# A change to a kernel

A Trainium2 kernel in Tile. Each change is traced through the code before it is run; then its result is given, and at the end why.

## The inputs

From the reference program:

~~~python
D_MODEL = 1024
BATCH = 1
SEQ = 512
DEPTH = 1
GRID_W = 64
HEAD_DIM = 64
N_Q_HEADS = 8
N_KV_HEADS = 2
GQA_GROUP = N_Q_HEADS // N_KV_HEADS
ATTN_W = N_Q_HEADS * HEAD_DIM
KV_W = N_KV_HEADS * HEAD_DIM
Q_BLOCK = 128
ROPE_THETA = 10000.0
SSD_HEAD_DIM = 64
SSD_HEADS = 8
SSD_W = SSD_HEADS * SSD_HEAD_DIM
SSD_GROUPS = 2
HEADS_PER_GROUP = SSD_HEADS // SSD_GROUPS
D_STATE = 64
D_CONV = 7
CONV_CH = SSD_W + 2 * SSD_GROUPS * D_STATE
CHUNK = 128
SPLIT_SIZES = (ATTN_W, KV_W, KV_W, SSD_W, CONV_CH, 2 * SSD_HEADS, 2 * D_MODEL)
IN_PROJ = sum(SPLIT_SIZES)
N_EXPERT_GROUPS = 4
EXPERTS_PER_GROUP = 4
N_EXPERTS = N_EXPERT_GROUPS * EXPERTS_PER_GROUP
TOP_K_IN_GROUP = 2
D_EXPERT = 512
EPS = 1e-6
kernel_name = "hybrid_gqa_ssd_hiermoe_block"
_drawn_inputs = setup_inputs
def setup_inputs(seed: int = 0) -> dict:
    key = jax.random.key(seed)
    ks = jax.random.split(key, 24)
    f32 = jnp.float32
    L = DEPTH
    def nrm(k, shape, fan_in):
        return jax.random.normal(k, shape, f32) * (fan_in ** -0.5)
    def gain(k, shape):
        return 1.0 + 0.02 * jax.random.normal(k, shape, f32)
    dt0 = jnp.exp(jax.random.uniform(ks[9], (L, 2, SSD_HEADS), f32, math.log(1e-3), math.log(1e-1)))
    dt_bias = dt0 + jnp.log(-jnp.expm1(-dt0))
    return {
        "x": jax.random.normal(ks[0], (BATCH, SEQ, D_MODEL), f32),
        "norm_mix_w": gain(ks[1], (L, D_MODEL)),
        "w_in": nrm(ks[2], (L, D_MODEL, IN_PROJ), D_MODEL),
        "b_gate": 0.02 * jax.random.normal(ks[3], (L, 2 * D_MODEL), f32),
        "q_norm_w": gain(ks[4], (L, HEAD_DIM)),
        "k_norm_w": gain(ks[5], (L, HEAD_DIM)),
        "w_attn_o": nrm(ks[6], (L, ATTN_W, D_MODEL), ATTN_W),
        "conv_w": nrm(ks[7], (L, D_CONV, CONV_CH), D_CONV),
        "conv_b": 0.02 * jax.random.normal(ks[8], (L, CONV_CH), f32),
        "dt_bias": dt_bias,
        "a_log": jnp.log(jax.random.uniform(ks[10], (L, 2, SSD_HEADS), f32, 1.0, 16.0)),
        "d_skip": 1.0 + 0.1 * jax.random.normal(ks[11], (L, SSD_HEADS), f32),
        "ssd_norm_w": gain(ks[12], (L, SSD_W)),
        "w_ssd_o": nrm(ks[13], (L, SSD_W, D_MODEL), SSD_W),
        "w_out": nrm(ks[14], (L, D_MODEL, D_MODEL), D_MODEL),
        "norm_ffn_w": gain(ks[15], (L, D_MODEL)),
        "w_router_group": nrm(ks[16], (L, D_MODEL, N_EXPERT_GROUPS), D_MODEL),
        "b_router_group": 0.01 * jax.random.normal(ks[17], (L, N_EXPERT_GROUPS), f32),
        "w_router_expert": nrm(ks[18], (L, D_MODEL, N_EXPERTS), D_MODEL),
        "b_router_expert": 0.01 * jax.random.normal(ks[19], (L, N_EXPERTS), f32),
        "w1": nrm(ks[20], (L, N_EXPERTS, D_MODEL, D_EXPERT), D_MODEL),
        "w3": nrm(ks[21], (L, N_EXPERTS, D_MODEL, D_EXPERT), D_MODEL),
        "w2": nrm(ks[22], (L, N_EXPERTS, D_EXPERT, D_MODEL), D_EXPERT),
    }
def setup_inputs(seed=0):
    import zlib
    import numpy as np
    out = dict(_drawn_inputs(seed))
    spreads = {}
    factors = {'b_gate': 4.849,
     'q_norm_w': 8.0,
     'k_norm_w': 8.0,
     'norm_ffn_w': 2.86,
     'b_router_group': 4.088,
     'b_router_expert': 8.0}
    for name, (base, spread) in spreads.items():
        noise = np.random.default_rng([zlib.crc32(name.encode()), seed]).standard_normal(out[name].shape)
        drawn = base * np.exp(spread * noise) if base else spread * noise
        out[name] = __import__('jax').numpy.asarray(drawn.astype(out[name].dtype))
    for name, factor in factors.items():
        out[name] = (out[name] * factor).astype(out[name].dtype)
    return out
~~~

## The kernel

This version passes the check below. Parts that the changes do not touch are left out, as marked.

~~~python
import math
from contextlib import ExitStack
import numpy as np
import concourse.bass as bass
import concourse.tile as tile
from concourse import mybir
from concourse._compat import with_exitstack
F32 = mybir.dt.float32
F32R = mybir.dt.float32r
BF16 = mybir.dt.bfloat16
I32 = mybir.dt.int32
AF = mybir.ActivationFunctionType
ALU = mybir.AluOpType
AX = mybir.AxisListType
PSUM = bass.MemoryType.PSUM
P = 128
S = 512
D = 1024
NT = S // P
KD = D // P
NH = 8
HD = 64
NE = 16
DE = 512
EPS = 1e-6
C_ID, C_TF, C_TB, C_TS, C_IO = 0, 128, 256, 384, 512
C_TOK = 640
C_TC = 644
C_COS = 652
C_SIN = C_COS + 256
C_N = C_SIN + 256
NB_RAW, NB_WHL = 3, 2
NA8, NA4, NA2 = 4, 8, 9
NE4, NE4B, NE4C = 16, 8, 1
NG, AHEAD = 3,2
HP = 100000
SK = (1, 2, 3, 4, 5, 6, 2)
SB = 3
ORD = "z0 z1 x4 x5 z2 x0 x1 z3 x2 x3"
P_A = (10, 3, 3, 2, 2, 2, 4, 2)
SPL = 2
F_C = 4
F_D = 4
F_E = 1.5
PSB = {"mm": 2, "sc": 3, "tp": 2, "ac": 1}
CAP, OVF = 96, 104
R_CW, R_CB, R_BG, R_SN, R_NF, R_N = 32, 74, 80, 96, 100, 108
def constants():
    c = np.zeros((P, C_N), np.float32)
    p = np.arange(P)
    c[:, C_ID:C_ID + P] = np.eye(P)
    c[:, C_TF:C_TF + P] = p[:, None] <= p[None, :]
    c[:, C_TB:C_TB + P] = p[:, None] >= p[None, :]
    c[:, C_TS:C_TS + P] = p[:, None] < p[None, :]
    c[:, C_IO:C_IO + P] = p[None, :]
    for t in range(NT):
        c[:, C_TOK + t] = t * P + p
        c[:, C_TC + 2 * t] = p
        c[:, C_TC + 2 * t + 1] = t * P
    tok = np.arange(S)
    half = HD // 2
    inv = (np.float32(10000.0) ** (-np.arange(0, half, 2, dtype=np.float32) / np.float32(half))).astype(np.float32)
    ang_r = (tok // 64).astype(np.float32)[:, None] * inv[None, :]
    ang_c = (tok % 64).astype(np.float32)[:, None] * inv[None, :]
    cos = np.concatenate([np.cos(ang_r)] * 2 + [np.cos(ang_c)] * 2, axis=1)
    sin = np.concatenate([-np.sin(ang_r), np.sin(ang_r), -np.sin(ang_c), np.sin(ang_c)], axis=1)
    c[:, C_COS:C_COS + 256] = cos.reshape(NT, P, HD).transpose(1, 0, 2).reshape(P, 256)
    c[:, C_SIN:C_SIN + 256] = sin.reshape(NT, P, HD).transpose(1, 0, 2).reshape(P, 256)
    return c
@with_exitstack
def tile_block(ctx: ExitStack, tc: tile.TileContext, x, norm_mix_w, w_in, b_gate, q_norm_w, k_norm_w,
               w_attn_o, conv_w, conv_b, dt_bias, a_log, d_skip, ssd_norm_w, w_ssd_o, w_out,
               norm_ffn_w, w_router_group, b_router_group, w_router_expert, b_router_expert,
               w1, w3, w2, consts, out):
    nc = tc.nc
    V, A, T, G = nc.vector, nc.scalar, nc.tensor, nc.gpsimd
    x, out = x[0], out[0]
    ctx.enter_context(tc.manual_schedule(engines={nc.sync.engine}))
    cp = ctx.enter_context(tc.tile_pool(name="cp", bufs=1))
    tiny = ctx.enter_context(tc.tile_pool(name="tiny", bufs=2))
    rawp = ctx.enter_context(tc.tile_pool(name="rawp", bufs=NB_RAW))
    whl = ctx.enter_context(tc.tile_pool(name="whl", bufs=NB_WHL))
    psp = ctx.enter_context(tc.tile_pool(name="psp", bufs=2, space=PSUM))
    h2_d = tc.dram_tile([S, D], F32, name="h2_d")
    at_d = tc.dram_tile([64, P], F32, name="at_d")
    tab_d = tc.dram_tile([NE, P, 2 * NT], F32, name="tab_d")
    def bank(tag, nm):
        return psp.tile([P, 512], F32, tag=tag, name=nm, bufs=PSB[tag])
    def pool(name, side=None):
        st = ExitStack()
        p = st.enter_context(tc.tile_pool(name=name, bufs=1, side=side, reuse_waits="tile"))
        return p, st
    def alloc(pl_, tag, kb, bufs):
        def f(nm, dt=F32, pat=None, **kw):
            t_ = pl_.tile([P, kb * 256], dt, tag=tag, name=nm, bufs=bufs)
            return t_.rearrange(pat, **kw) if pat else t_
        return f
    def rsqrt(y, v, n, nm, tmp=None):
        if tmp is None:
            t = tiny.tile([P, n], I32, tag="rq_t%d" % n, name=nm + "_t")
            a = tiny.tile([P, n], F32, tag="rq_a%d" % n, name=nm + "_a")
        else:
            t, a = tmp
        V.tensor_scalar(t, v.bitcast(I32), 1, None, op0=ALU.logical_shift_right)
        V.tensor_scalar(y.bitcast(I32), t, -1, 0x5F3759DF, op0=ALU.mult, op1=ALU.add)
        for _ in range(3):
            V.tensor_tensor(a, y, y, op=ALU.mult)
            V.scalar_tensor_tensor(a, a, -0.5, v, op0=ALU.mult, op1=ALU.mult)
            V.scalar_tensor_tensor(y, a, 1.5, y, op0=ALU.add, op1=ALU.mult)
    def split(hi, lo, src):
        A.activation(hi, src, AF.Copy)
        V.tensor_tensor(lo, src, hi.bitcast(F32), op=ALU.subtract)
    wpools, wcount = [whl], [0]
    r4 = alloc(rawp, "raw", 4, NB_RAW)
    def hl_pair(nm):
        wp = wpools[wcount[0] % len(wpools)]
        wcount[0] += 1
        return [wp.tile([P, 1024], F32R, tag=x_, name=nm + "_" + x_) for x_ in ("hi", "lo")]
    def wsplit(raw, k, n, nm, after=None):
        hi, lo = [t_[:, :k * n].rearrange("p (k n) -> p k n", k=k) for t_ in hl_pair(nm)]
        if after:
            with tc.issue_after(after[0].ins):
                A.activation(hi, raw, AF.Copy)
            with tc.issue_after(after[1].ins):
                V.tensor_tensor(lo, raw, hi.bitcast(F32), op=ALU.subtract)
        else:
            with tc.high_priority(HP):
                split(hi, lo, raw)
        return hi, lo
    def piece(k, n, nm, parts):
        raw = rawp.tile([P, 1024], F32, tag="raw", name=nm + "_r")[:, :k * n].rearrange("p (k n) -> p k n", k=k)
        for (a, b, s) in parts:
            nc.sync.dma_start(raw[:, :, a:b], s)
        return wsplit(raw, k, n, nm)
    def mm3(ps, lh, ll, rh, rl, first, last):
        T.matmul(ps, lhsT=lh, rhs=rh, start=first, stop=False)
        T.matmul(ps, lhsT=lh, rhs=rl, start=False, stop=False)
        T.matmul(ps, lhsT=ll, rhs=rh, start=False, stop=last)
# ... lines 139 to 146 left out
    def a2(nm, dt=F32, pat=None, **kw):
        t_ = ap1.tile([P, 520], dt, tag="a2", name=nm, bufs=NA2)[:, 0:512]
        return t_.rearrange(pat, **kw) if pat else t_
    b2, b4 = a2, a4
    xp2 = [a8("x%d" % i, F32, "p (t d) -> p t d", t=2) for i in range(2)]
# ... lines 152 to 156 left out
    def load_x(t):
        xt = xp2[t // 2][:, t % 2, :]
        nc.sync.dma_start(xt, x[t * P:(t + 1) * P, :])
        xts.append(xt)
    KV_K = (0, 3, 6, 8)
# ... lines 162 to 169 left out
    cst = cp.tile([P, C_COS], F32, name="cst")
# ... lines 171 to 175 left out
    identr = cp.tile([P, P], F32R, name="identr")
    ones = cp.tile([P, P], F32, name="ones")
    G.memset(ones, 1.0)
    rows = cp.tile([P, P], F32, name="rows")
    G.memset(rows, 0.0)
    pc = cp.tile([P, R_N], F32, name="pc")
    prm = cp.tile([P, 180], F32, name="prm")
    for a, b, s in ((0, 16, dt_bias), (16, 32, a_log), (32, 96, q_norm_w), (96, 160, k_norm_w),
                    (160, 164, b_router_group), (164, 180, b_router_expert)):
        s = s[0] if len(s.shape) == 2 else s[0].rearrange("a b -> (a b)")
        G.dma_start(prm[:, a:b], s.partition_broadcast(P))
    wr = cp.tile([P, KD, 20], F32, name="wr")
# ... lines 188 to 192 left out
    qkr = [qp.tile([P, 640], F32, tag="qk", name="qk%d" % t, bufs=4) for t in range(NT)]
    v_s = qp.tile([P, NT, 2, P], F32R, tag="v_s", name="v_s")
    dtr = cp.tile([P, NT, 16], F32, name="dtr")
    kvw, qw = [], []
    def tok_weights():
        for k0, k1, raw in zip(KV_K[:-1], KV_K[1:], kvraw):
            n = (k1 - k0) * 272
            pair = hl_pair("kv%d" % k0) if k1 < KD else [kvl[:, 0:n], kvl[:, n:2 * n]]
            pair = [t_[:, :n].rearrange("p (k n) -> p k n", n=272) for t_ in pair]
            split(pair[0], pair[1], raw)
            kvw.extend([(pair[0][:, k, :], pair[1][:, k, :]) for k in range(k1 - k0)])
        qw[:] = [[g8("qw%s%d" % (x_, i), F32R, "p (k n) -> p k n", k=4) for x_ in "hl"] for i in range(2)]
        for k0 in range(0, KD, 2):
            raw = r4("q_r%d" % k0, F32, "p (k n) -> p k n", k=2)
            nc.sync.dma_start(raw, w_in_v[:, k0:k0 + 2, 0:512])
            if k0 in (2, 6):
                load_x(2 if k0 == 2 else 3)
            kk = k0 % 4
            split(qw[k0 // 4][0][:, kk:kk + 2, :], qw[k0 // 4][1][:, kk:kk + 2, :], raw)
    def tok_proj(t):
        bk = bank("sc", "kv_b%d" % t)
        ts_ = slice(t * P, (t + 1) * P)
        for k in range(KD):
# ... lines 216 to 227 left out
    ss1 = cp.tile([P, NT], F32, name="ss1")
    rs1 = cp.tile([P, NT], F32, name="rs1")
    def norm1(t):
# ... lines 231 to 235 left out
        for kb in range(2):
            pt = bank("tp", "ptx%d_%d" % (t, kb))
            for j in range(4):
                T.transpose(pt[:, j * P:(j + 1) * P], xts[t][:, (kb * 4 + j) * P:(kb * 4 + j + 1) * P], ident)
            split(hTh[kb][:, :, t * P:(t + 1) * P], hTl[kb][:, :, t * P:(t + 1) * P],
                  pt.rearrange("p (k s) -> p k s", k=4))
        return a_, v_
    ssq = cp.tile([P, NT, 10], F32, name="ssq")
    rsq = cp.tile([P, NT, 10], F32, name="rsq")
    def qk_norm(t):
# ... lines 246 to 252 left out
        V.tensor_tensor(qv, qv, rsq[:, t, :].unsqueeze(2).to_broadcast([P, 10, HD]), op=ALU.mult)
        for j, (a, n) in enumerate(((0, 8), (8, 2))):
            src = qv[:, a:a + n, :].rearrange("p h (e b c) -> p h e b c", e=2, b=2)
            dst = t1.rearrange("p (h e b c) -> p h e b c", e=2, b=2, c=16)[:, a:a + n]
# ... lines 257 to 262 left out
        V.tensor_tensor(qkr[t], qkr[t], t1, op=ALU.add)
    _, v_h = norm1(0)
    with tc.issue_after(v_h.ins):
        tok_weights()
        wsw = cp.tile([P, 2, HD], F32, name="wsw")
        for j in range(2):
            w_ = prm[:, 32 + 64 * j:96 + 64 * j]
            for b in range(2):
                V.tensor_copy(wsw[:, j, :].rearrange("p (a b c) -> p a b c", a=2, b=2)[:, :, b, :],
                              w_.rearrange("p (a b c) -> p a b c", a=2, b=2)[:, :, 1 - b, :])
        cs_t = b4("cs_t")[:, 0:512]
        G.dma_start(cs_t, consts[:, C_COS:C_COS + 512])
        wc = b2("wc", F32, "p (j t d) -> p j t d", j=2, t=NT)
        ws = b2("ws", F32, "p (j t d) -> p j t d", j=2, t=NT)
        for j in range(2):
            w_ = prm[:, 32 + 64 * j:96 + 64 * j]
            sc = 1.0 / math.sqrt(HD) if j == 0 else 1.0
            for src, base, dst in ((w_, 0, wc), (wsw[:, j, :], 256, ws)):
                V.scalar_tensor_tensor(dst[:, j], cs_t[:, base:base + 256].rearrange("p (t d) -> p t d", t=NT), sc,
                                       src.unsqueeze(1).to_broadcast([P, NT, HD]), op0=ALU.mult, op1=ALU.mult)
    norm1(1)
    tok_proj(0)
    norm1(2)
    qk_norm(0)
    tok_proj(1)
    a_sq, v_h = norm1(3)
    qk_norm(1)
    tok_proj(2)
    qk_norm(2)
    tok_proj(3)
    qk_norm(3)
    dsk = cp.tile([4, 2], F32, name="dsk")
    nc.sync.dma_start(dsk, d_skip[0].rearrange("(m h) -> m h", h=2))
    nc.sync.dma_start(rows[R_CW:R_CW + 42, :], conv_w[0].rearrange("j (m p) -> (j m) p", p=P))
    nc.sync.dma_start(rows[R_CB:R_CB + 6, :], conv_b[0].rearrange("(m p) -> m p", p=P))
    nc.sync.dma_start(rows[R_BG:R_BG + 16, :], b_gate[0].rearrange("(m p) -> m p", p=P))
    nc.sync.dma_start(rows[R_NF:R_NF + 8, :], norm_ffn_w[0].rearrange("(m p) -> m p", p=P))
    nc.sync.dma_start(rows[R_SN:R_SN + 4, :], ssd_norm_w[0].rearrange("(m p) -> m p", p=P))
    V.tensor_copy(rows[0:4, :].rearrange("p (h q) -> p h q", h=2), dsk.unsqueeze(2).to_broadcast([4, 2, 64]))
    pst = bank("tp", "pst")
    T.transpose(pst[:, :P], rows, ident)
    after_h = ExitStack()
    after_h.enter_context(tc.issue_after(v_h.ins))
    V.tensor_copy(pc, pst[:, :R_N])
    V.tensor_copy(identr, ident)
    rc = cp.tile([P, NT, NE, 5], BF16, name="rc")
    V.tensor_copy(rc[:, :, :, 0:2],
                  cst[:, C_TC:C_TC + 8].rearrange("p (t j) -> p t j", j=2).unsqueeze(2).to_broadcast([P, NT, NE, 2]))
    tkd = cp.tile([P, NT], F32, name="tkd")
    V.tensor_scalar(tkd, cst[:, C_TOK:C_TOK + NT], float(1 - S), None, op0=ALU.add)
    onb = cp.tile([P, P], BF16, name="onb")
    tsb = cp.tile([P, P], BF16, name="tsb")
    V.memset(onb, 1.0)
    V.tensor_copy(tsb, cst[:, C_TS:C_TS + P])
    after_h.close()
    aexp = cp.tile([P, 16], F32, name="aexp")
    with tc.issue_after(a_sq.ins):
        A.activation(aexp, prm[:, 16:32], AF.Exp)
    order = ExitStack()
    order.enter_context(tc.manual_schedule(engines={T.engine, A.engine, V.engine}))
    xT = a8("xT", F32, K4, k=4)
    BC = a4("BC", F32, "p (k s) -> p k s", k=2)
    x_tok = a8("x_tok", F32, K4, k=4)
    B_tok = a2("B_tok", F32, "p (c n) -> p c n", c=NT)
    Cd = a4("Cd", F32, "p (g s) -> p g s", g=2)
    zs = g8("zs", F32, K4, k=4)
    gat = []
    def xc(m):
        return xT[:, m, :] if m < 4 else BC[:, m - 4, :]
    later, clock = [], [0.0, 0]
    def defer(n, f):
        later.append((clock[1] + n, f))
    def ev_x(m, bk):
        u_ = ap1.tile([P, 520], F32, tag="a2", name="up%d" % m, bufs=NA2)
        def head():
            V.memset(u_[:, 0:3], 0.0)
            V.memset(u_[:, S + 3:S + 6], 0.0)
            A.activation(u_[:, 3:S + 3], bk, AF.Copy)
            A.activation(xc(m), u_[:, 0:S], AF.Identity,
                         scale=pc[:, R_CW + m:R_CW + m + 1], bias=pc[:, R_CB + m:R_CB + m + 1])
        def taps(q0, q1):
            for q in range(q0, q1):
                i = R_CW + q * 6 + m
                V.scalar_tensor_tensor(xc(m), u_[:, q:q + S], pc[:, i:i + 1], xc(m), op0=ALU.mult, op1=ALU.add)
        defer(1, head)
        defer(3, lambda: taps(1, 4))
        defer(6, lambda: taps(4, 7))
        defer(10, lambda: A.activation(xc(m), xc(m), AF.Silu))
        def tok():
            pt = bank("tp", "pxt%d" % m)
            for c in range(NT):
                T.transpose(pt[:, c * P:(c + 1) * P], xc(m)[:, c * P:(c + 1) * P], ident)
            dst = B_tok if m == 4 else x_tok[:, :, m * P:(m + 1) * P]
            defer(1, lambda: A.activation(dst, pt.rearrange("p (c n) -> p c n", c=NT), AF.Copy))
        def cd():
            for g in range(2):
                for hf in range(2):
                    A.activation(Cd[hf * 64:(hf + 1) * 64, g, :], BC[g * 64:(g + 1) * 64, 1, :], AF.Copy)
        defer(12, cd if m == 5 else tok)
    def ev_z(m, bk):
        defer(1, lambda: A.activation(zs[:, m, :], bk, AF.Silu))
    def ev_g(m, bk):
        if m % 4 == 0:
            gat.append(g8("gat%d" % (m // 4), F32, K4, k=4))
        g_ = gat[m // 4]
        defer(1, lambda: A.activation(g_[:, m % 4, :], bk, AF.Identity, bias=pc[:, R_BG + m:R_BG + m + 1]))
    chunks = [(c_[0], int(c_[1:])) for c_ in ORD.split()]
    chunks += [("g", m) for m in range(16) if ("g", m) not in chunks]
    base = {"x": (1280, ev_x), "z": (768, ev_z), "g": (2064, ev_g)}
    craw, csplit = {}, {}
    def chunk_load(i):
        if i < len(chunks):
            kind, m = chunks[i]
            c0 = base[kind][0] + m * P
            craw[i] = r4("wc_r%d" % i, F32, "p (k n) -> p k n", k=KD)
            nc.sync.dma_start(craw[i], w_in_v[:, :, c0:c0 + P])
    def chunk_split(i):
        if i < len(chunks):
            hi, lo = [t_.rearrange("p (k n) -> p k n", k=KD) for t_ in hl_pair("wc%d" % i)]
            raw = craw.pop(i)
            csplit[i] = hi, lo
            A.activation(hi, raw, AF.Copy)
            defer(1, lambda: V.tensor_tensor(lo, raw, hi.bitcast(F32), op=ALU.subtract))
            defer(1, lambda: chunk_load(i + NB_RAW))
    def stream():
        for i, (kind, m) in enumerate(chunks):
            wh, wl = csplit.pop(i)
            bk = bank("mm", "%s_b%d" % (kind, m))
            for k in range(KD):
                mm3(bk, wh[:, k, :], wl[:, k, :], hTh[k // 4][:, k % 4, :], hTl[k // 4][:, k % 4, :],
                    k == 0, k == KD - 1)
                if k == SPL:
                    chunk_split(i + 1)
                if k == KD - 1:
                    base[kind][1](m, bk)
                yield
    units = stream()
    def tick():
        clock[1] += 1
        for r_ in sorted([r_ for r_ in later if r_[0] <= clock[1]], key=lambda r_: r_[0]):
            later.remove(r_)
            r_[1]()
    def fill(n):
        clock[0] += n
        while clock[0] >= 1:
            clock[0] -= 1
            next(units, None)
            tick()
    for i in range(NB_RAW):
        chunk_load(i)
    chunk_split(0)
    tick()
    fill(P_A[0])
    def pair_split(dst, src):
        A.activation(dst[:, :, 0, :], src, AF.Copy)
        V.tensor_tensor(dst[:, :, 1, :], src, dst[:, :, 0, :].bitcast(F32), op=ALU.subtract)
    def head_t(tiles, j, nm):
        pt = psp.tile([P, 512], F32R, tag="tp", name=nm)
        for t in range(NT):
            T.transpose(pt[:, t * P:(t + 1) * P], tiles[t][:, j, :, :].rearrange("p a d -> p (a d)"), identr)
        return pt.bitcast(F32)
    def t64(nm, f=NT * 16):
        return cp.tile([P, f], F32, name=nm)
    dt, da, An, wend, etot = [t64(n).rearrange("p (c d h) -> p c d h", c=NT, d=2)
                              for n in ("dt", "da", "An", "wend", "etot")]
    def fl(ap):
        return ap.rearrange("p c d h -> p (c d h)")
    dr2 = dtr.rearrange("p c d -> p (c d)")
    sf = a2("sf")
    u, r, s_, z_, pl = [sf[:, i * 64:(i + 1) * 64] for i in range(5)]
    V.scalar_tensor_tensor(u, dr2, -1.0, dr2, op0=ALU.mult, op1=ALU.min)
    A.activation(u, u, AF.Exp)
    fill(P_A[1])
    V.tensor_scalar(r, u, 2.0, None, op0=ALU.add)
    V.reciprocal(r, r)
    V.tensor_tensor(s_, u, r, op=ALU.mult)
    V.tensor_tensor(z_, s_, s_, op=ALU.mult)
    V.tensor_scalar(pl, z_, 1.0 / 17, None, op0=ALU.mult)
    for n in (15, 13, 11, 9, 7, 5, 3):
        V.scalar_tensor_tensor(pl, pl, 1.0 / n, z_, op0=ALU.add, op1=ALU.mult)
    V.scalar_tensor_tensor(pl, pl, 1.0, s_, op0=ALU.add, op1=ALU.mult)
    V.tensor_scalar(u, dr2, 0.0, None, op0=ALU.max)
    V.scalar_tensor_tensor(fl(dt), pl, 2.0, u, op0=ALU.mult, op1=ALU.add)
    V.scalar_tensor_tensor(da.rearrange("p c d h -> p c (d h)"), dt.rearrange("p c d h -> p c (d h)"), -1.0,
                           aexp.unsqueeze(1).to_broadcast([P, NT, 16]), op0=ALU.mult, op1=ALU.mult)
    fill(P_A[2])
    pa = bank("sc", "pa")
    T.matmul(pa[:, 0:32], lhsT=trif, rhs=da[:, :, 0, :], start=True, stop=True)
    T.matmul(pa[:, 32:64], lhsT=trib, rhs=da[:, :, 1, :], start=True, stop=True)
    T.matmul(pa[:, 64:128], lhsT=ones, rhs=fl(da), start=True, stop=True)
    fill(P_A[3])
    for d in range(2):
        V.tensor_copy(An[:, :, d, :], pa[:, d * 32:(d + 1) * 32].rearrange("p (c h) -> p c h", h=8))
    V.tensor_tensor(fl(wend), pa[:, 64:128], fl(An), op=ALU.subtract)
    A.activation(fl(etot), pa[:, 64:128], AF.Exp)
    A.activation(wend, wend, AF.Exp)
    fill(P_A[4])
    V.tensor_tensor(wend, wend, dt, op=ALU.mult)
    pat = bank("sc", "pat")
    T.transpose(pat[:64, :P], fl(An), ident)
    fill(P_A[5])
    at_s = cp.tile([64, P], F32, name="at_s")
    V.tensor_copy(at_s, pat[:64, :P])
    G.dma_start(at_d, at_s)
    ksh = b4("ksh", F32R, "p (g s) -> p g s", g=2)
    ksl = b4("ksl", F32R, "p (g s) -> p g s", g=2)
    kd = []
    for t in range(NT):
        k_ = b2("kd%d" % t, F32R, "p (g j a d) -> p g j a d", g=2, j=2, a=2)
        src = qkr[t][:, 512:640].rearrange("p (g d) -> p g d", g=2)
        for a_ in range(2):
            A.activation(k_[:, :, 0, a_, :], src, AF.Copy)
        for a_ in range(2):
            V.tensor_tensor(k_[:, :, 1, a_, :], src, k_[:, :, 0, 0, :].bitcast(F32), op=ALU.subtract)
        kd.append(k_.rearrange("p g j a d -> p (g j) a d"))
        fill(P_A[6])
    for g in range(2):
        for j_, dst in enumerate((ksh, ksl)):
            ph = head_t(kd, 2 * g + j_, "pk%d_%d" % (g, j_))
            fill(P_A[7])
            A.activation(dst[:, g, :], ph, AF.Copy)
    fill(8 * max(i for i, c_ in enumerate(chunks) if c_[0] == "x") + 22 - clock[1])
    St = a8("St", F32, K4, k=4)
    Sa = a8("Sa", F32, K4, k=4)
    xws = {}
    def state_in(c):
        xw = a4("xw%d" % c, F32, "p (d h q) -> p d h q", d=2, h=8)
        for d in range(2):
            V.tensor_tensor(xw[:, d], x_tok[:, c, :].rearrange("p (h q) -> p h q", q=64),
                            wend[:, c, d, :].unsqueeze(2).to_broadcast([P, 8, 64]), op=ALU.mult)
        xws[c] = xw
    def state(c):
        xw = xws.pop(c)
        for g in range(2):
            st = bank("sc", "st%d_%d" % (c, g))
            for d in range(2):
                T.matmul(st[d * 64:(d + 1) * 64, :256], lhsT=B_tok[:, c, g * 64:(g + 1) * 64],
                         rhs=xw[:, d, g * 4:g * 4 + 4, :].rearrange("p h q -> p (h q)"), start=True, stop=True)
            A.activation(St[:, c, g * 256:(g + 1) * 256], st[:, :256], AF.Copy)
    def carry(i):
        d, cur = i
        nxt = cur + 1 - 2 * d
        sl = slice(d * 64, d * 64 + 64)
        if cur == (0, 3)[d]:
            V.memset(Sa[sl, cur, :], 0.0)
            V.tensor_copy(Sa[sl, nxt, :], St[sl, cur, :])
        else:
            V.tensor_tensor(Sa[sl, nxt, :].rearrange("p (h q) -> p h q", q=64),
                            Sa[sl, cur, :].rearrange("p (h q) -> p h q", q=64),
                            etot[sl, cur, d, :].unsqueeze(2).to_broadcast([64, 8, 64]), op=ALU.mult)
            V.tensor_tensor(Sa[sl, nxt, :], Sa[sl, nxt, :], St[sl, cur, :], op=ALU.add)
    yT = g8("yT", F32, K4, k=4)
    ssd, pys = {}, {}
    def parts(u):
        c, g = divmod(u, 2)
        return c, g, "%d_%d" % (c, g), slice(c * P, (c + 1) * P)
    def ssd_load(u):
        c, g, un, cs = parts(u)
        Ab = a4("Ab" + un, F32, "p (d h i) -> p d h i", d=2, h=4)
        for d in range(2):
            r0 = c * 16 + d * 8 + g * 4
            G.dma_start(Ab[:, d].rearrange("p h i -> p (h i)"),
                        at_d[r0:r0 + 4, :].rearrange("r i -> (r i)").partition_broadcast(P))
        Eb = a2("Eb" + un)
        for d in range(2):
            r0 = c * 16 + d * 8 + g * 4
            G.dma_start(Eb[d * 64:(d + 1) * 64, :],
                        at_d[r0:r0 + 4, :].rearrange("r i -> (r i)").partition_broadcast(64))
        ssd[u] = Ab, Eb.rearrange("p (h i) -> p h i", h=4)
    def ssd_decay(u):
        c, g, un, cs = parts(u)
        gs_ = slice(g * 64, (g + 1) * 64)
        Ab, E2 = ssd[u]
        pcb = bank("sc", "pcb" + un)
        T.matmul(pcb[:, :P], lhsT=BC[gs_, 0, cs], rhs=BC[gs_, 1, cs], start=True, stop=True)
        seg = a4("seg" + un, F32, "p (d h i) -> p d h i", d=2, h=4)
        for d in range(2):
            for hh in range(4):
                A.activation(seg[:, d, hh, :], Ab[:, d, hh, :], AF.Relu,
                             bias=An[:, c, d, g * 4 + hh:g * 4 + hh + 1], scale=-1.0)
        A.activation(seg, seg, AF.Exp, scale=-1.0)
        A.activation(E2, E2, AF.Exp)
        ssd[u] = pcb, seg, E2
    def ssd_mix(u):
        c, g, un, cs = parts(u)
        pcb, seg, E2 = ssd[u]
        cbm = tiny.tile([P, 2, P], F32, tag="cbm", name="cbm" + un)
        V.tensor_tensor(cbm[:, 0, :], pcb[:, :P], trif, op=ALU.mult)
        V.tensor_tensor(cbm[:, 1, :], pcb[:, :P], trib, op=ALU.mult)
        for d in range(2):
            for hh in range(4):
                V.scalar_tensor_tensor(seg[:, d, hh, :], seg[:, d, hh, :],
                                       dt[:, c, d, g * 4 + hh:g * 4 + hh + 1], cbm[:, d, :],
                                       op0=ALU.mult, op1=ALU.mult)
        M = a2("M" + un, F32, "p (h i) -> p h i", h=4)
        V.tensor_tensor(M, seg[:, 0], seg[:, 1], op=ALU.add)
        V.tensor_tensor(E2, E2, Cd[:, g, cs].unsqueeze(1).to_broadcast([P, 4, P]), op=ALU.mult)
        ssd[u] = M, E2
    def ssd_out(u):
        c, g, un, cs = parts(u)
        if g == 0:
            pys[c] = bank("ac", "py%d" % c)
        py = pys[c]
        M, E2 = ssd.pop(u)
        for hh in range(4):
            h = g * 4 + hh
            o = py[(h % 2) * 64:(h % 2) * 64 + 64, (h // 2) * P:(h // 2 + 1) * P]
            T.matmul(o, lhsT=x_tok[:, c, h * 64:(h + 1) * 64], rhs=M[:, hh, :], start=True, stop=False)
            T.matmul(o, lhsT=Sa[:, c, h * 64:(h + 1) * 64], rhs=E2[:, hh, :], start=False, stop=True)
        if g == 1:
            defer(1, lambda: y_out(c))
    ps_ = bank("sc", "pssq")
    def y_out(c):
        cs = slice(c * P, (c + 1) * P)
        for m in range(4):
            V.scalar_tensor_tensor(yT[:, m, cs], xT[:, m, cs], pc[:, m:m + 1], pys[c][:, m * P:(m + 1) * P],
                                   op0=ALU.mult, op1=ALU.add)
        V.tensor_tensor(yT[:, :, cs], yT[:, :, cs], zs[:, :, cs], op=ALU.mult)
        defer(2, lambda: A.activation(zs[:, :, cs], yT[:, :, cs], AF.Square))
        defer(4, lambda: y_ss(c))
    def y_ss(t):
        for m in range(4):
            T.matmul(ps_[:, 2 * t:2 * t + 2], lhsT=zs[:, m, t * P:(t + 1) * P], rhs=ones[:, 0:2],
                     start=(m == 0), stop=(m == 3))
    def run(steps, n):
        for i in sorted(steps):
            for _, f, a in sorted(steps[i], key=lambda r_: r_[0]):
                f(a)
            fill(n(i))
    steps = {}
    def at(i, o, f, a):
        steps.setdefault(i, []).append((o, f, a))
    for c in range(NT):
        at(c, 3, state_in, c)
        at(c + 1, 0, state, c)
    for i, k in ((3, (0, 0)), (4, (0, 1)), (5, (0, 2)), (5, (1, 3)), (5, (1, 2)), (5, (1, 1))):
        at(i, 1, carry, k)
    for u in range(2 * NT):
        at(SB + u - 1, 4, ssd_load, u)
        at(SB + u, 6, ssd_decay, u)
        at(SB + u + 1, 5, ssd_mix, u)
        at(SB + u + 2, 2, ssd_out, u)
    run(steps, lambda i: F_C if i < SB else F_D)
    vy = cp.tile([P, NT], F32, name="vy")
    ry = cp.tile([P, NT], F32, name="ry")
    attT_h = a8("attT_h", F32R, K4, k=4)
    attT_l = a8("attT_l", F32R, K4, k=4)
    ssdT_h = a8("ssdT_h", F32R, K4, k=4)
    ssdT_l = a8("ssdT_l", F32R, K4, k=4)
    def y_norm():
        V.tensor_scalar(vy, ps_[:, 0:2 * NT].rearrange("p (t j) -> p t j", j=2)[:, :, 0], 1.0 / 512, EPS,
                        op0=ALU.mult, op1=ALU.add)
        rsqrt(ry, vy, NT, "rsy")
        defer(2, y_rr)
    def y_rr():
        rr = bank("sc", "prr")
        for t in range(NT):
            T.matmul(rr[:, t * P:(t + 1) * P], lhsT=ry[:, t:t + 1].to_broadcast([P, P]), rhs=ident,
                     start=True, stop=True)
        for m in range(4):
            defer(1 + 2 * m, lambda m=m: y_scale(m, rr))
    def y_scale(m, rr):
        V.tensor_tensor(yT[:, m, :], yT[:, m, :], rr, op=ALU.mult)
        sw = pc[:, R_SN + m:R_SN + m + 1]
        A.activation(ssdT_h[:, m, :], yT[:, m, :], AF.Copy, scale=sw)
        V.scalar_tensor_tensor(ssdT_l[:, m, :], yT[:, m, :], sw, ssdT_h[:, m, :].bitcast(F32),
                               op0=ALU.mult, op1=ALU.subtract)
    defer(7, y_norm)
    ar, qss, qd = None, {}, None
    def q_heads(h):
        nonlocal qd
        if h % 4 == 0:
            qd = []
            for i in range(2):
                q2_ = b4("qd%d_%d" % (h, i), F32R, "p (t h a d) -> p t h a d", t=2, h=4, a=2)
                for t in range(2):
                    pair_split(q2_[:, t], qkr[2 * i + t][:, h * HD:(h + 4) * HD].rearrange("p (h d) -> p h d", d=HD))
                    qd.append(q2_[:, t])
        qss[h] = b2("qs%d" % h, F32R)
        A.activation(qss[h], head_t(qd, h % 4, "pqt%d" % h), AF.Copy)
    prs, pts, pos, ars = {}, {}, {}, {}
    scs, sms = {}, {}
    def scores(u):
        h, qt = divmod(u, NT)
        kv = h // 4
        sc = scs[u] = bank("sc", "sc%d" % u)
        ql = qss[h][:, qt * P:(qt + 1) * P]
        T.matmul(sc, lhsT=ql, rhs=ksh[:, kv, :], start=True, stop=False)
        T.matmul(sc, lhsT=ql, rhs=ksl[:, kv, :], start=False, stop=True)
    def softmax(u):
        sc = scs.pop(u)
        nm = tiny.tile([P, 1], F32, tag="nm", name="nm%d" % u, bufs=4)
        V.tensor_reduce(nm, sc, axis=AX.X, op=ALU.max, negate=True)
        pr_ = prs[u] = b2("pr%d" % u)
        sm = sms[u] = tiny.tile([P, 1], F32, tag="sm", name="sm%d" % u, bufs=4)
        A.activation(pr_, sc, AF.Exp, bias=nm, accum_out=sm)
    def normalize(u):
        sm, pr_ = sms.pop(u), prs[u]
        V.reciprocal(sm, sm)
        V.tensor_scalar(pr_, pr_, sm, None, op0=ALU.mult)
    def probs_t(u):
        pr_ = prs.pop(u)
        pt = scs[u] = bank("tp", "ppt%d" % u)
        for kt in range(NT):
            T.transpose(pt[:, kt * P:(kt + 1) * P], pr_[:, kt * P:(kt + 1) * P], ident)
    def probs_split(u):
        if u % 2 == 0:
            pts[u // 2] = [b4("PT%s%d" % (x_, u // 2), F32R, "p (k q) -> p k q", k=NT) for x_ in "hl"]
        PTh, PTl = pts[u // 2]
        q2 = slice((u % 2) * P, (u % 2 + 1) * P)
        split(PTh[:, :, q2], PTl[:, :, q2], scs.pop(u).rearrange("p (k q) -> p k q", k=NT))
    def values(j):
        h, qh = divmod(j, 2)
        if qh == 0:
            pos[h] = bank("ac", "po%d" % h)
        PTh, PTl = pts.pop(j)
        o = pos[h][:, qh * 256:(qh + 1) * 256]
        for kt in range(NT):
            T.matmul(o, lhsT=v_s[:, kt, h // 4, :], rhs=PTh[:, kt, :], start=(kt == 0), stop=False)
            T.matmul(o, lhsT=v_s[:, kt, h // 4, :], rhs=PTl[:, kt, :], start=False, stop=(kt == NT - 1))
    def head_out(h):
        hb = (h % 2) * 64
        if h % 2 == 0:
            ars[0] = b2("ar%d" % h)
        ar = ars[0]
        tm = b2("tm%d" % h)[0:64, :]
        po = pos.pop(h)
        A.activation(tm, po[64:128, :], AF.Copy)
        V.tensor_tensor(ar[hb:hb + 64, :], po[0:64, :], tm, op=ALU.add)
        if h % 2 == 1:
            split(attT_h[:, h // 2, :], attT_l[:, h // 2, :], ar)
    steps = {}
    for u in range(NH * NT):
        at(u, 3, scores, u)
        at(u + SK[0], 6, softmax, u)
        at(u + SK[1], 4, normalize, u)
        at(u + SK[2], 2, probs_t, u)
        at(u + SK[3], 5, probs_split, u)
    for h in range(NH):
        at(h * NT - SK[6], 7, q_heads, h)
        for qh in range(2):
            at(h * NT + 2 * qh + 1 + SK[4], 1, values, 2 * h + qh)
        at(h * NT + 3 + SK[5], 0, head_out, h)
    run(steps, lambda i: F_E)
    fill(1000)
    for i in range(4):
        A.activation(gat[i], gat[i], AF.Sigmoid)
# ... lines 710 to 738 left out
    ep = ctx.enter_context(tc.tile_pool(name="ep", bufs=1, reuse_waits="tile"))
    e4 = alloc(ep, "e4", 4, NE4)
    whl2 = ctx.enter_context(tc.tile_pool(name="whl2", bufs=2, reuse_waits="tile"))
# ... lines 742 to 745 left out
    wr_h = cp.tile([P, KD, 20], F32R, name="wr_h")
    wr_l = cp.tile([P, KD, 20], F32R, name="wr_l")
    V.tensor_tensor(wr, wr, pc[:, R_NF:R_NF + KD].unsqueeze(2).to_broadcast([P, KD, 20]), op=ALU.mult)
    split(wr_h, wr_l, wr)
    mk = cp.tile([P, NT, NE], BF16, name="mk")
    cw = cp.tile([P, NT, NE], F32, name="cw")
    x2h = [lp.tile([P, 2, D], F32, tag="x2", name="x2_%d" % i, bufs=2) for i in range(2)]
# ... lines 753 to 758 left out
    def wout_piece(nh, kq):
        return piece(2, 512, "wt%d_%d" % (nh, kq), [(0, 512, wv[:, kq * 2:kq * 2 + 2, nh * 512:(nh + 1) * 512])])
    def wout_mm(bk, t, kq, w):
        for k in range(2):
            kk = kq * 2 + k
            ts_ = slice(t * P, (t + 1) * P)
            mm3(bk, mTh[kk // 4][:, kk % 4, ts_], mTl[kk // 4][:, kk % 4, ts_], w[0][:, k, :], w[1][:, k, :],
                kk == 0, kk == KD - 1)
    def x2_add(t, nh, bk):
        ns = slice(nh * 512, (nh + 1) * 512)
        xs = x2h[t // 2][:, t % 2, ns]
        V.tensor_tensor(xs, xs, bk, op=ALU.add)
        sqj = lp.tile([P, 512], F32, tag="sqj", name="sqj%d_%d" % (t, nh))
        A.activation(sqj, xs, AF.Square, accum_out=ssh[:, t, nh:nh + 1])
    lgb = {}
    def u_half(t, kb):
        uh = l2("uh%d_%d" % (t, kb), F32R, K4, k=4)
        ul = l2("ul%d_%d" % (t, kb), F32R, K4, k=4)
        pt = bank("tp", "ph2_%d_%d" % (t, kb))
        for j in range(4):
            T.transpose(pt[:, j * P:(j + 1) * P], x2h[t // 2][:, t % 2, (kb * 4 + j) * P:(kb * 4 + j + 1) * P], ident)
        split(uh, ul, pt.rearrange(K4, k=4))
        if kb == 0:
            lgb[t] = bank("sc", "plg%d" % t)
        pl_ = lgb[t]
        for k in range(4):
            kk = kb * 4 + k
            mm3(pl_[:20, :P], wr_h[:, kk, :], wr_l[:, kk, :], uh[:, k, :], ul[:, k, :], kk == 0, kk == KD - 1)
    def logits_t(t):
        lgT = lp.tile([20, P], F32, tag="lgT", name="lgT%d" % t)
        V.tensor_copy(lgT, lgb[t][:20, :P])
        T.transpose(plt_[:, t * 20:(t + 1) * 20], lgT, ident[:20, :20])
    plt_ = bank("ac", "plt")
    ssh = cp.tile([P, NT, 2], F32, name="ssh")
    ss2 = cp.tile([P, NT], F32, name="ss2")
    rs2 = cp.tile([P, NT], F32, name="rs2")
    def h2_out(t0, t1):
        tp_ = slice(t0, t1)
        V.reduce_sum(ss2[:, tp_], ssh[:, tp_, :], axis=AX.X)
        V.tensor_scalar(ss2[:, tp_], ss2[:, tp_], 1.0 / D, EPS, op0=ALU.mult, op1=ALU.add)
        rsqrt(rs2[:, tp_], ss2[:, tp_], t1 - t0, "rs2_%d" % t0)
        for t in range(t0, t1):
            V.scalar_tensor_tensor(us[t], x2h[t // 2][:, t % 2, :], rs2[:, t:t + 1], nfw, op0=ALU.mult, op1=ALU.mult)
            G.dma_start(h2_d[t * P:(t + 1) * P, :], us[t])
    def rt(nm, shape, dt_=F32):
        return lp.tile([P] + shape, dt_, tag="r_" + nm, name="r_" + nm)
    lg = rt("lg", [NT, 20])
    def lg_t(t):
        V.scalar_tensor_tensor(lg[:, t, :], plt_[:, t * 20:(t + 1) * 20], rs2[:, t:t + 1], prm[:, 160:180],
                               op0=ALU.mult, op1=ALU.add)
    tags = ("mm", "mm", "sc", "sc")
    pos = [bank(tags[t], "px0_%d" % t) for t in range(NT)]
    for kq in range(4):
# ... lines 812 to 836 left out
    def b4_(a):
        return a.unsqueeze(2).to_broadcast([P, n5, 4])
# ... lines 839 to 859 left out
    for t in range(NT):
        V.scalar_tensor_tensor(mk[:, t, :].rearrange("p (g k) -> p g k", g=4),
                               wnv[:, t, 4:20].rearrange("p (g k) -> p g k", g=4), 1.5,
                               go[:, t, :].unsqueeze(2).to_broadcast([P, 4, 4]), op0=ALU.is_gt, op1=ALU.mult)
    pp = bank("sc", "pp")
    for t in range(NT):
        o = pp[:, t * NE:(t + 1) * NE]
# ... lines 867 to 869 left out
    slot = cp.tile([P, NT, NE], F32, name="slot")
    V.scalar_tensor_tensor(slot, mk, -1.0, tkd.unsqueeze(2).to_broadcast([P, NT, NE]), op0=ALU.add, op1=ALU.mult)
    V.tensor_tensor(slot, slot, pp[:, 0:NT * NE].rearrange("p (t e) -> p t e", t=NT), op=ALU.add)
    oh0 = lp.tile([P, NT, CAP], F32, tag="oh0", name="oh0")
# ... lines 874 to 877 left out
    for kb in range(2):
        pt = bank("tp", "pg0_%d" % kb)
        for j in range(4):
            for t in range(NT):
                T.matmul(pt[:, j * P:j * P + CAP], lhsT=us[t][:, (kb * 4 + j) * P:(kb * 4 + j + 1) * P],
                         rhs=oh0[:, t, :], start=(t == 0), stop=(t == NT - 1))
        split(hh0[:, kb * 4:kb * 4 + 4, :], hl0[:, kb * 4:kb * 4 + 4, :], pt.rearrange(K4, k=4)[:, :, :CAP])
    df = rt("df", [NT, NE])
    wsum = rt("wsum", [NT])
# ... lines 887 to 897 left out
    V.tensor_copy(rc[:, :, :, 4], df)
    pcn = bank("sc", "pcn")
    for t in range(NT):
        T.matmul(pcn[:, 0:NE], lhsT=onb, rhs=mk[:, t, :], start=(t == 0), stop=(t == NT - 1))
    cnt = cp.tile([P, NE], F32, name="cnt")
# ... lines 903 to 908 left out
    def hilo(tag, bufs, k, nm, n):
        t_ = xp.tile([P, k, OVF], F32R, tag=tag, name=nm, bufs=bufs)
        return t_[:, :, :n]
    def slots(sl, rhs_cols, nm, n):
        pi = bank("tp", "pi" + nm)
        oh = xp.tile([P, NT, OVF], BF16, tag="oh", name="oh" + nm, bufs=2)
        V.tensor_tensor(oh[:, :, :n], iota[:, :n].unsqueeze(1).to_broadcast([P, NT, n]),
# ... lines 916 to 919 left out
        ix = tiny.tile([P, 1], I32, tag="ix", name="ix" + nm, bufs=6)
        V.tensor_scalar(ix[:n], pi[:n, 0:1], pi[:n, 1:2], None, op0=ALU.add)
        ti = tiny.tile([P, 1], F32, tag="ti", name="ti" + nm, bufs=6)
        V.reduce_sum(ti[:n], pi[:n, 2:5], axis=AX.X)
        return ix, ti[:n]
    def stage0(sl, rhs_cols, nm, n=CAP):
        with tc.high_priority(2 * HP):
            ix, c = slots(sl, rhs_cols, nm, n)
        if nm == "e0":
            return ix, c, None
        g = gb("g" + nm)
        G.indirect_dma_start(g[:n], None, h2_d, bass.IndirectOffsetOnAxis(ap=ix[:n, 0:1], axis=0))
        return ix, c, g
# ... lines 933 to 936 left out
    def epiece(src, k, n, nm, after=None):
        raw = raws[ecount[0]](nm + "_r", F32, "p (k n) -> p k n", k=k)
        ecount[0] += 1
        nc.sync.dma_start(raw, src)
        return wsplit(raw, k, n, nm, after)
    def tokens_in(st, nm, n=CAP):
        ix, c, g = st
        hh_ = hilo("hh", 4, KD, "hh" + nm, n)
        hl_ = hilo("hh", 4, KD, "hl" + nm, n)
        with tc.high_priority(2 * HP):
            for kb in range(2):
                pt = bank("tp", "pg%s_%d" % (nm, kb))
                for j in range(4):
                    T.transpose(pt[:, j * P:j * P + n], g[:n, (kb * 4 + j) * P:(kb * 4 + j + 1) * P], ident[:n, :n])
                split(hh_[:, kb * 4:kb * 4 + 4, :], hl_[:, kb * 4:kb * 4 + 4, :],
                      pt.rearrange("p (k s) -> p k s", k=4)[:, :, :n])
        return ix, c, hh_, hl_
    def up(st, w, nm, n=CAP, after=None):
        ix, c, hh_, hl_ = st
        p_ = bank("mm", "p" + nm)
        for q in range(4):
            wh, wl = epiece(w[:, q * 2:q * 2 + 2, :], 2, 512, "%s_%d" % (nm, q), after)
            for k in range(2):
                kk = q * 2 + k
                mm3(p_[:n], hh_[:, kk, :], hl_[:, kk, :], wh[:, k, :], wl[:, k, :], kk == 0, kk == KD - 1)
        return p_
    def gate(st, pu, pv, nm, n=CAP):
        sl = b2("sl" + nm)
        with tc.high_priority(2 * HP):
            A.activation(sl[:n], pu[:n], AF.Silu)
            V.tensor_tensor(sl[:n], sl[:n], pv[:n], op=ALU.mult)
        return st[0], st[1], sl
    def gated(st, nm, n=CAP):
        ix, c, sl = st
        gh = hilo("gh", 4, 4, "gh" + nm, n)
        gl = hilo("gh", 4, 4, "gl" + nm, n)
        with tc.high_priority(2 * HP):
            pt = bank("tp", "pq" + nm)
            for j in range(4):
                T.transpose(pt[:, j * P:j * P + n], sl[:n, j * P:(j + 1) * P], ident[:n, :n])
            split(gh, gl, pt.rearrange("p (k s) -> p k s", k=4)[:, :, :n])
        return ix, c, gh, gl
    def down(st, w2s, nm, n=CAP):
        ix, c, gh, gl = st
        py = [bank("sc", "y%d%s" % (nb, nm)) for nb in range(2)]
        for k in range(4):
            wh, wl = epiece(w2s[:, k:k + 1, :], 1, D, "w%s_%d" % (nm, k))
            for nb in range(2):
                ns = slice(nb * 512, (nb + 1) * 512)
                mm3(py[nb][:n], gh[:, k, :], gl[:, k, :], wh[:, 0, ns], wl[:, 0, ns], k == 0, k == 3)
        y = yb("ys" + nm)
        for nb in range(2):
            A.activation(y[:n, nb * 512:(nb + 1) * 512], py[nb][:n], AF.Copy, scale=c)
        G.indirect_dma_start(out, bass.IndirectOffsetOnAxis(ap=ix[:n, 0:1], axis=0), y[:n], None,
                             compute_op=ALU.add)
# ... lines 992 to 994 left out
    def do0(e):
        return stage0(slot[:, :, e], lambda t: rc[:, t, e, :], "e%d" % e)
# ... lines 997 to 999 left out
    for e in range(NE):
        en = "e%d" % e
        if e + AHEAD < NE:
            s0[e + AHEAD] = do0(e + AHEAD)
        pu = up(hx, w1v[e], "u" + en, after=early if e == 0 else None)
        if e > 0:
            gx = gated(sx, "e%d" % (e - 1))
# ... lines 1007 to 1013 left out
    nxi = cp.tile([P, NE + 1], I32, name="nxi")
    nxf = cp.tile([P, NE + 1], F32, name="nxf")
# ... lines 1016 to 1020 left out
    tab = cp.tile([P, NE, 2 * NT], F32, name="tab")
# ... lines 1022 to 1024 left out
    cur = cp.tile([P, 2 * NT], F32, name="cur")
    rcx = cp.tile([P, NT, 5], BF16, name="rcx")
    dfx = cp.tile([P, NT], F32, name="dfx")
# ... lines 1028 to 1050 left out
_INS = ["x", "norm_mix_w", "w_in", "b_gate", "q_norm_w", "k_norm_w", "w_attn_o", "conv_w", "conv_b",
        "dt_bias", "a_log", "d_skip", "ssd_norm_w", "w_ssd_o", "w_out", "norm_ffn_w",
        "w_router_group", "b_router_group", "w_router_expert", "b_router_expert", "w1", "w3", "w2"]
def kernel(**inputs):
# ... lines 1055 to 1060 left out
    for name, a in vals.items():
        arrays["in_%s_dram" % name] = a
        args.append(nc.dram_tensor("in_%s_dram" % name, a.shape, mybir.dt.from_np(a.dtype), kind="ExternalInput").ap())
    args.append(nc.dram_tensor("out_0_dram", (1, S, D), F32, kind="ExternalOutput").ap())
# ... lines 1065 to 1069 left out
~~~

## The check

Each version is built for the chip and then run in the instruction-level simulator with its race detector on. The run must end, and the outputs must be finite and agree with the reference within bounds. A version can fail by a data race, a semaphore race, a deadlock, NaN or inf, wrong values, a read of memory that it has not written, or a refusal by the build. The simulator fills memory that was never written with NaN and refuses most reads of bytes that still belong to an earlier tile. Tile gives a tile its slot at its first write; tiles of one tag take their slots in the order in which the code first writes them, while other ready work may be reordered; a deadlock over slots is found when the kernel is built. The race detector takes semaphore waits and drains, with what follows from them, as order. Queue order serves between TensorE's matmuls and transposes, except in the row-tile case below; on another engine it does not order a compute instruction's write after an earlier compute instruction's read, whatever the distance. It also counts as data races, when nothing orders them, two engines on one PSUM bank and 32-partition quadrant, reads included; two matmuls from different row tiles of one tiling mode into one bank and quadrant; and two Pool instructions in which different Q7 cores both read or both write the same 16 partitions, the cores being counted from each operand's start partition. A wait on an engine's compute instruction covers its earlier compute instructions. Most reads of SBUF or PSUM bytes last written under another tensor's name are refused, padding included.

## Change 1, to the kernel above

~~~diff
--- before.py
+++ after.py
@@ -34,10 +34,10 @@
 NE4, NE4B, NE4C = 16, 8, 1
 NG, AHEAD = 3,2
 HP = 100000
-SK = (1, 2, 3, 4, 5, 6, 2)
-SB = 3
+SK = (1, 2, 3, 4, 6, 7, 3)
+SB = 4
 ORD = "z0 z1 x4 x5 z2 x0 x1 z3 x2 x3"
-P_A = (10, 3, 3, 2, 2, 2, 4, 2)
+P_A = (4, 4, 12, 3, 2, 2, 3, 2)
 SPL = 2
 F_C = 4
 F_D = 4
@@ -358,7 +358,7 @@
             for g in range(2):
                 for hf in range(2):
                     A.activation(Cd[hf * 64:(hf + 1) * 64, g, :], BC[g * 64:(g + 1) * 64, 1, :], AF.Copy)
-        defer(12, cd if m == 5 else tok)
+        defer(14, cd if m == 5 else tok)
     def ev_z(m, bk):
         defer(1, lambda: A.activation(zs[:, m, :], bk, AF.Silu))
     def ev_g(m, bk):
@@ -417,7 +417,7 @@
         A.activation(dst[:, :, 0, :], src, AF.Copy)
         V.tensor_tensor(dst[:, :, 1, :], src, dst[:, :, 0, :].bitcast(F32), op=ALU.subtract)
     def head_t(tiles, j, nm):
-        pt = psp.tile([P, 512], F32R, tag="tp", name=nm)
+        pt = psp.tile([P, 512], F32R, tag="sc", name=nm, bufs=PSB["sc"])
         for t in range(NT):
             T.transpose(pt[:, t * P:(t + 1) * P], tiles[t][:, j, :, :].rearrange("p a d -> p (a d)"), identr)
         return pt.bitcast(F32)
@@ -561,7 +561,7 @@
     def ssd_out(u):
         c, g, un, cs = parts(u)
         if g == 0:
-            pys[c] = bank("ac", "py%d" % c)
+            pys[c] = bank("tp", "py%d" % c)
         py = pys[c]
         M, E2 = ssd.pop(u)
         for hh in range(4):
~~~

### Trace

1. Hunks in order.
   - `SK` moves values from +5 to +6, head_out from +6 to +7 and q_heads from -2 to -3. `SB` goes 3 to 4. `P_A` re-deals the fills before the scan.
   - `defer(12, cd ... tok)` becomes `defer(14, ...)`. It touches x_tok, B_tok, Cd and the "tp" banks pxt.
   - head_t moves from tag "tp" (2 banks) to "sc" (3 banks).
   - py moves from "ac" (1 bank) to "tp".

2. SK, "ac" bank. values(2h) opens po at step 4h+1+6 = 4h+7, and values(2h+1) runs at 4h+9. head_out(h) runs at 4h+10 and the next po opens at 4h+11. One live at a time, so one bank suffices.

3. SK, tag a4 (8 slots). PT pair j starts at step 2j+4 and its values run at 2j+7, order 1. Pair j+1 starts at 2j+6 and pair j+2 at 2j+8, so two pairs are live: 4 tiles. With ksh, ksl and two qd tiles that is 8. The second qd set starts at step 16-3 = 13, after q_heads(3) at step 9. It fits exactly.
   For a2 (9 slots): three pr, two qs, ar and tm make 7.

4. SB. The last carries, (0,2), (1,3), (1,2) and (1,1), run at step 5, and ssd_out(0) at SB+2 = 6. For a4, BC, Cd, ksh and ksl take 4; at step s, Ab(s-3), Ab(s-4) and seg(s-4) make 7. xw3 is popped by `state` at step 4 order 0, before that step's load. No slot cycle.

5. P_A. The fills before the final one sum to 4+4+12+3+2+2 = 27, plus 4*3 = 12, plus 4*2 = 8, in all 47. The initial `tick()` gives 1, so the clock is 48. kd tiles begin at clock 28; a2 then holds at most four kd, B_tok and one up tile, beside dead tiles whose reads are already issued. Fine.

6. head_t on "sc". In the pk loop each bank is evacuated before the next opens, and pa and pat have been read earlier. In attention, at step 1, softmax(0) precedes q_heads(1), leaving scores(1), the new head tile and prr or pssq: 3 of 3. pssq is last read by y_norm, two ticks before prr opens. It fits.

7. py on "tp". py(c) opens at ssd_out(2c); y_out(c) follows ssd_out(2c+1) by one tick, and F_D is 4. One py is live plus at most one pxt. Later, ppt(u+1) opens with ppt(u) live: two banks. No cycle.

8. defer(14). Does every x_tok column exist before its first read? The n-th `next(units)` runs at clock n: the first follows the initial tick, and each is followed by one tick. The last x chunk is x3, index 9; its k = 7 is unit 80, at clock 80. There ev_x defers head to 81, taps to 83 and 86, Silu to 90 and tok to 94. tok itself only transposes into pxt3; the SBUF write is `defer(1, lambda: A.activation(dst, ...))`, thus clock 95.
   For comparison, x4 at unit 24 gives tok at 38 and a B_tok write at 39, well before use.

9. Where does the filling stop? `fill(8 * max(...) + 22 - clock[1])` is fill(72+22-48) = fill(46), ending at clock 94. All earlier counts are integers, so no fraction remains. In the tick that reaches 94, the list of due items is built before tok appends the (95, copy) entry, so that copy stays pending. With the old delay, tok ran at 92 and the copy at 93, inside the fill.

10. Next in the code, `run` starts at i = 0. It calls `f(a)` before `fill(n(i))`, and steps[0] holds only state_in(0). That issues `V.tensor_tensor(xw[:, d], x_tok[:, c, :]...)` over all 512 columns. Columns 384:512 (heads 6 and 7) come only from `x_tok[:, :, m * P:(m + 1) * P]` with m = 3, issued at clock 95 in the following fill. Does dependency tracking repair this? It sees the read traced first and the write later, so the write must wait for the read. V is under manual_schedule and keeps its own order. No other printed line writes those columns under the name x_tok.

11. The read is certain on every schedule. It takes bytes never written as x_tok: NaN fill, or an earlier a8 tile's leftovers. Its product feeds state(0), St and Sa. state_in(1) comes after a fill of 4 and is safe. Cd (m = 5, clock 46) is complete in time.

12. Weighing: slot counts and PSUM banks close, so no build deadlock is expected. The one fault is x_tok[:, 0, 384:512] being read one tick before its evacuation is issued. Spreading NaN would be its consequence; the first event is the read of unwritten tile data. The forecast is failure by that read.

Verdict before the run: it reads memory that it has not written, or goes out of bounds (chance of passing: 4 in 100).

### Result

The version read memory that it had not written, or went out of bounds.

~~~text
RuntimeError: Attempt to read data for sbuf tensor x_tok_652 (id: 82) accessed memory that's potentially conflicting with
  - nx_91 (line 95, id: 8)
~~~

## Trying a fix

Steps 8 to 10 found it: x_tok_652 (id 82) is read by state_in(0) at clock 94, before the m = 3 copy of clock 95. nx_91 (line 95, id 8) is the earlier owner of those bytes. The pre-scan fill must grow by the two ticks that the delay gained.

~~~diff
--- before.py
+++ after.py
@@ -482,5 +482,5 @@
             fill(P_A[7])
             A.activation(dst[:, g, :], ph, AF.Copy)
-    fill(8 * max(i for i, c_ in enumerate(chunks) if c_[0] == "x") + 22 - clock[1])
+    fill(8 * max(i for i, c_ in enumerate(chunks) if c_[0] == "x") + 24 - clock[1])
     St = a8("St", F32, K4, k=4)
     Sa = a8("Sa", F32, K4, k=4)
~~~

The fill becomes 72 + 24 - 48 = 48 and ends at clock 96, so tok at 94 and its copy at 95 are both issued before state_in(0). The scan keeps its one-tick margin of the passing kernel. Two more stream units run first, with no new tile in the scan. The remaining risk is a second fault from the exactly full a4 slots, the three sc banks or py on tp; each count closes on recounting. Chance of passing: 86 in 100.

The patched version passed the check.

The run confirms that the longer fill cures the fault: the copy is now issued before `state_in(0)` reads. The patched version was not run on a chip. The first try's "must grow by the two ticks" is too strong: `+ 23` ends the fill at clock 95, whose tick already issues the copy. `+ 24` gives up two ticks of scan start, and nothing of the change. The slot and bank counts were tested only together, and the a4 count takes its eight slots from `NA4`, since the definition of `a4` is not among the printed lines.

## Why change 1 failed

The deciding rule, that most reads of bytes last written under another tensor's name are refused, is the check's. Before the change, `defer(12, ...)` put the copy at 93, inside a fill that ended at 94; nothing but that one tick protected the read.

A chip would be harmed too (not run): the instruction order in the program is wrong, so heads 6 and 7 of chunk 0 would enter the state from leftover data.

The trace in hindsight. The forecast was right and by the right cause. Steps 8 to 10 decided it, and recounting gives the same numbers, among them clock 48 before the final fill, `fill(46)`, and 92 and 93 for the old delay.

Step 11 left open whether the bytes would be NaN fill or an earlier tile's; the message settles it as an earlier tile. Its line 95 is the `pl_.tile(...)` call inside `alloc`; the call that gives the tile its name is not printed. The patched version, which differs from the failing one only in the length of that fill, supports the closing of the `SK`, `SB`, "sc" and "tp" checks in the simulator. Step 3 counts one `pr` tile too many for a2: at a step s, `probs_t(s - 3)` at order 2 comes before `softmax(s - 1)` at order 6, so at most two are live and the sum is 6, not 7. The error is on the safe side of the nine slots. The trace named no second fault.

To carry over. When a deferred step is delayed in a hand-clocked schedule, add up the whole chain, including the `defer` it issues itself, and compare the tick of the last write with the tick at which the fill before the first reader ends.
